# A change to a kernel

A Trainium2 kernel in Tile. Each change is traced through the code before it is run; then its result is given, and at the end why.

## The inputs

From the reference program:

~~~python
D_MODEL = 1024
BATCH = 1
SEQ = 256
DEPTH = 1
MEM_LEN = 256
MEM_HEADS = 4
MEM_HEAD_DIM = D_MODEL // MEM_HEADS
A_HEADS = 8
A_HEAD_DIM = 64
A_WIDTH = A_HEADS * A_HEAD_DIM
MOBA_BLOCK = 256
MOBA_TOPK = 3
B_HEADS = 4
B_QK_DIM = 64
B_V_DIM = 2 * B_QK_DIM
B_QK_WIDTH = B_HEADS * 2 * B_QK_DIM
B_WIDTH = B_HEADS * B_V_DIM
MIX_WIDTH = A_WIDTH + B_WIDTH
IN_WIDTH = 3 * A_WIDTH + 2 * B_QK_WIDTH + B_WIDTH
IN_SPLITS = [A_WIDTH, 2 * A_WIDTH, 3 * A_WIDTH, 3 * A_WIDTH + B_QK_WIDTH, 3 * A_WIDTH + 2 * B_QK_WIDTH]
N_ATT_HEADS = A_HEADS + B_HEADS
REL_BUCKETS = 32
REL_MAX_DIST = 128
D_FF = -(-8 * D_MODEL // (3 * 256)) * 256
Q_BLOCK = 128
EPS = 1e-6
NEG_INF = -1e30
DEPTH_2 = 2
HEAD_DIM = 64
ATTN_Q_HEADS = 8
ATTN_KV_HEADS = 2
ATTN_GROUP = ATTN_Q_HEADS // ATTN_KV_HEADS
WINDOW = 128
ATTN_BLOCK = 128
ROPE_THETA = 10000.0
ATTN_WIDTH = ATTN_Q_HEADS * HEAD_DIM
KV_WIDTH = ATTN_KV_HEADS * HEAD_DIM
CONV_WIDTH = D_MODEL // 2
SHORT_CONV_K = 3
GLA_HEADS = 4
def setup_inputs(seed=0):
    out = dict(first_inputs(seed))
    for name, value in second_inputs(seed + 1).items():
        if name != "x":
            out[name + "_2"] = value
    return out
def setup_inputs(seed=0):
    import zlib
    import numpy as np
    out = dict(_drawn_inputs(seed))
    spreads = {}
    factors = {'moba_out_g': 3.037,
     'diff_subln_g': 3.437,
     'cross_norm_g': 8.0,
     'mem_norm_g': 8.0,
     'ffn_norm_g': 3.022,
     'ffn_conv_b_2': 3.083,
     'ple_norm_2': 5.677,
     'hy_q_norm_2': 8.0,
     'hy_k_norm_2': 8.0,
     'gla_gate_bias_2': 2.961,
     'gla_o_norm_2': 3.019,
     'hy_sinks_2': 6.493}
    for name, (base, spread) in spreads.items():
        noise = np.random.default_rng([zlib.crc32(name.encode()), seed]).standard_normal(out[name].shape)
        drawn = base * np.exp(spread * noise) if base else spread * noise
        out[name] = __import__('jax').numpy.asarray(drawn.astype(out[name].dtype))
    for name, factor in factors.items():
        out[name] = (out[name] * factor).astype(out[name].dtype)
    return out
~~~

## The kernel

This version passes the check below. Parts that the changes do not touch are left out, as marked.

~~~python
import math
from contextlib import ExitStack
import numpy as np
import concourse.bass as bass
import concourse.tile as tile
from concourse import mybir
from concourse._compat import with_exitstack
F32 = mybir.dt.float32
F32R = mybir.dt.float32r
I32 = mybir.dt.int32
AF = mybir.ActivationFunctionType
ALU = mybir.AluOpType
AX = mybir.AxisListType
PSUM = bass.MemoryType.PSUM
DRAM = bass.MemoryType.DRAM
P = 128
D = 1024
S = 256
DFF = 2816
EPS = 1e-6
NEG = -1e30
LAMBDA_INIT = 0.8 - 0.6 * math.exp(-0.3 * 0)
MAGIC = 12582912.0
# ... lines 24 to 26 left out
LEVELS = (64, 32, 16, 8, 4, 2, 1)
# ... lines 28 to 30 left out
    tri = (t[None, :] >= t[:, None]).astype(np.float32) / 16.0
    win = np.where(np.concatenate([t[None, :] > t[:, None], t[None, :] <= t[:, None]], 1), 0.0, NEG).astype(np.float32)
    lvl = np.zeros((P, len(LEVELS), 64), np.int32)
# ... lines 34 to 48 left out
def body(ctx: ExitStack, tc: tile.TileContext, a, out):
    nc = tc.nc
    const = ctx.enter_context(tc.tile_pool(name="const", bufs=1))
    wp = ctx.enter_context(tc.tile_pool(name="wp", bufs=3))
    s4 = ctx.enter_context(tc.tile_pool(name="s4", bufs=22))
    t2 = ctx.enter_context(tc.tile_pool(name="t2", bufs=10))
    sm = ctx.enter_context(tc.tile_pool(name="sm", bufs=3))
    ps = ctx.enter_context(tc.tile_pool(name="ps", bufs=4, space=PSUM))
    pa = ctx.enter_context(tc.tile_pool(name="pa", bufs=3, space=PSUM))
    po = ctx.enter_context(tc.tile_pool(name="po", bufs=1, space=PSUM))
    dr = ctx.enter_context(tc.tile_pool(name="dr", bufs=1, space=DRAM))
    uid = [0]
    def nm(p):
        uid[0] += 1
        return f"{p}{uid[0]}"
    def T4(dt=F32):
        return s4.tile([P, 1024], dt, tag="s4", name=nm("a"))
    def T4k(dt=F32):
        return T4(dt).rearrange("p (k t) -> p k t", k=4)
    def T2(dt=F32):
        return t2.tile([P, 512], dt, tag="t2", name=nm("t"))
    def SM(n, tag):
        return sm.tile([P, n], F32, tag=tag, name=nm(tag))
    def BM():
        return ps.tile([P, 512], F32, tag="mm", name=nm("mm"))
    def BA():
        return pa.tile([P, 512], F32, tag="at", name=nm("at"))
    def BO():
        return po.tile([P, 512], F32, tag="ob", name=nm("ob"))
    def bc(ap, shape):
        return ap.to_broadcast(shape)
    small = nc.gpsimd.dma_start
    ident = const.tile([P, P], F32, name="ident")
    nc.sync.dma_start(ident, a["c_ident"])
    def vec(ap):
        return ap.rearrange("(k p) -> k p", p=P)
    def row_bcast(ap, n):
        return ap.rearrange("(o n) -> o n", o=1).to_broadcast([P, n])
    def columns(dst, aps, dma=small):
        raw, o = const.tile([P, P], F32, tag="rows", bufs=4, name=nm("rows")), 0
        for ap in aps:
            dma(raw[o:o + ap.shape[0], :], ap)
            o += ap.shape[0]
        def finish():
            b = BA()
            nc.tensor.transpose(b[:, :o], raw[:o, :], ident[:o, :o])
            nc.vector.tensor_copy(dst, b[:, :o])
        return finish
    gain = {}
    def gains(items, dma=small):
        tl = const.tile([P, sum(ap.shape[0] for _, ap in items)], F32, name=nm("gain"))
        o = 0
        for n, ap in items:
            gain[n] = tl[:, o:o + ap.shape[0]]
            o += ap.shape[0]
        return columns(tl, [ap for _, ap in items], dma)
    ones = const.tile([P, P], F32, name="ones")
    nc.gpsimd.memset(ones, 1.0)
    warm = const.tile([P, 1], F32, name="warm")
    def table(func):
        nc.scalar.activation(warm, ones[:, :1], func)
    table(AF.Sqrt)
    XT = const.tile([P, 8, S], F32, name="XT")
    xin = a["x"][0].rearrange("(t p) d -> p t d", p=P)
    xtok = [T4().rearrange("p (t d) -> p t d", t=2) for _ in range(2)]
    nc.sync.dma_start(xtok[0], xin[:, :, :512])
    gains([("mix", vec(a["mix_norm_g"][0]))], nc.sync.dma_start)()
    tri = const.tile([P, P], F32, name="tri")
    win = const.tile([P, S], F32, name="win")
    lvl = const.tile([P, len(LEVELS), 64], I32, name="lvl")
    gmoba = const.tile([P, 512], F32, name="gmoba")
    gsub = const.tile([P, P], F32, name="gsub")
    ggla = const.tile([P, 256], F32, name="ggla")
    gq = const.tile([P, 64], F32, name="gq")
    gk = const.tile([P, 64], F32, name="gk")
    FC = const.tile([P, 2, 4, 44], F32, name="FC")
    plan = []
    def plan_F(groups, k0s=(0, 4), nk=8):
        for k0 in k0s:
            for cols in groups:
                segs, o = [], 0
                for src, c0, wd in cols:
                    segs.append((src, k0, c0, wd, o))
                    o += wd
                plan.append((segs, min(4, nk - k0), o))
    def plan_T(src, c0, W, nk=8):
        plan_F([[(src, c0, W)]], range(0, nk, 4), nk)
    def plan_all():
        def one(src, c0):
            plan_F([[(src, c0, 512)]])
        def both(src, order=(0, 4)):
            plan_F([[(src, 0, 512)], [(src, 512, 512)]], order)
        def ffn(up, gate0, down):
            for j in range(0, DFF, 256):
                plan_F([[(gate0[0], gate0[1] + j, 256), (up[0], up[1] + j, 256)]])
            for half in range(2):
                plan_F([[(down, half * 512, 512)]], range(0, 22, 4), 22)
        src = a["w_in"][0]
# ... lines 147 to 156 left out
        src = a["hy_w_in_2"][0]
# ... lines 158 to 174 left out
    raws, parts = {}, {}
    loads, copies, splits = [0], [0, 0], [0, 0]
    def load(part=None):
        c = loads[0]
        if c == len(plan):
            return
        segs, nk, W = plan[c]
        if part in (None, 0):
            raws[c] = wp.tile([P, 4, 512], F32, tag="wr", name=nm("wr"))
        if part in (None, 3):
            loads[0] += 1
        for src, k0, c0, wd, o in segs:
            if part is not None:
                c0, wd, o = c0 + part * P, P, part * P
            nc.sync.dma_start(
                raws[c][:, :nk, o:o + wd],
                src[k0 * P:(k0 + nk) * P, c0:c0 + wd].rearrange("(k p) c -> p k c", p=P),
            )
    def split_first(f):
        if f == 0:
            parts[0] = tuple(wp.tile([P, 4, 512], F32R, tag=g, name=nm(g)) for g in ("wh", "wl"))
        split(*(z[:, :, f * P:(f + 1) * P] for z in (raws[0], *parts[0])))
        if f == 3:
            copies[0] = splits[0] = 1
            load()
    def step(at):
        c, k = at
        at[:] = [c, k + 1] if k + 1 < plan[c][1] else [c + 1, 0]
        return c, k, plan[c][2]
    def copy_next():
        if copies[0] < len(plan):
            c, k, W = step(copies)
            if k == 0:
                parts[c] = tuple(wp.tile([P, 4, 512], F32R, tag=g, name=nm(g)) for g in ("wh", "wl"))
            nc.scalar.copy(parts[c][0][:, k, :W], raws[c][:, k, :W])
    def split_next():
        if splits[0] < len(plan):
            if copies == splits:
                copy_next()
            c, k, W = step(splits)
            wh, wl = parts[c]
            nc.vector.tensor_sub(wl[:, k, :W], raws[c][:, k, :W], wh[:, k, :W])
            if splits[1] == 0:
                load()
    use = [0]
    def take():
        use[0] += 1
        return parts[use[0] - 1]
    lag = [0.0]
    def ease(n):
        lag[0] = min(lag[0] + n, 5)
    def ahead(q):
        i = use[0] - 1
        if i == 0:
            return
        cum = [sum(x[1] for x in plan[:c]) for c in (i + 2, i + 3)]
        goal = cum[0] + (q + 1) * (cum[1] - cum[0]) // 4 - max(4 - i, 0) - int(lag[0])
        lag[0] = max(lag[0] - 0.34, 0)
        while sum(x[1] for x in plan[:splits[0]]) + splits[1] < goal:
            split_next()
            if copies == splits and splits[1]:
                copy_next()
    def split(src, hi, lo):
        nc.scalar.copy(hi, src)
        nc.vector.tensor_sub(lo, src, hi)
    later = []
    def after(n, f):
        later.append([n, f])
    def quarter():
        for x in list(later):
            x[0] -= 1
            if x[0] <= 0:
                later.remove(x)
                x[1]()
    def flush():
        while later:
            quarter()
    side = []
    def tick():
        while side:
            try:
                next(side[0])
                return
            except StopIteration:
                side.pop(0)
    def drain():
        while side:
            tick()
    def group_F(h, groups=1, k0s=(0, 4), nk=8, done=None, late=0):
        banks = [[BM() for _ in range(2)] for _ in range(groups)]
        n, tot = [[0, 0] for _ in range(groups)], nk * 6
        for k0 in k0s:
            if groups > 1 and k0 != k0s[0]:
                drain()
            kn = min(4, nk - k0)
            for g in range(groups):
                wh, wl = take()
                for f in range(4):
                    ahead(f)
                    b = f // 2
                    dst = banks[g][b][:, (f % 2) * S:(f % 2) * S + S]
                    for k in range(kn):
                        hi, lo = h[k0 + k]
                        for w, x in ((wh, hi), (wh, lo), (wl, hi)):
                            nc.tensor.matmul(dst, w[:, k, f * P:(f + 1) * P], x, start=n[g][b] == 0, stop=n[g][b] == tot - 1)
                            n[g][b] += 1
                    quarter()
                    if f % 2 and done and k0 == k0s[-1]:
                        if late:
                            after(late, lambda i=2 * g + b, bank=banks[g][b]: done(i, bank))
                        else:
                            done(2 * g + b, banks[g][b])
                    tick()
        return banks
    def group_T(h, W, nk=8):
# ... lines 290 to 307 left out
    def new_h():
        hs = []
        for _ in range(2):
            hi, lo = T4k(F32R), T4k(F32R)
            hs += [(hi[:, k, :], lo[:, k, :]) for k in range(4)]
        return hs
    def transposes(src, kp):
        b = v3(BA(), 2)
        for j in range(2):
            for t in range(2):
                nc.tensor.transpose(b[:, j, t * P:(t + 1) * P], src[:, t, (kp * 2 + j) * P:(kp * 2 + j + 1) * P], ident)
        return b
    def trans_in(src, h, half, kp, gn):
        b, k0 = transposes(src, kp), half * 4 + kp * 2
        for j in range(2):
            nc.scalar.activation(h[k0 + j][0], b[:, j, :], AF.Copy, scale=gn[:, k0 + j:k0 + j + 1])
        for j in range(2):
            nc.vector.scalar_tensor_tensor(h[k0 + j][1], b[:, j, :], gn[:, k0 + j:k0 + j + 1], h[k0 + j][0], ALU.mult, ALU.subtract)
    def sumsq(src, ss, half):
        for t in range(2):
            junk = T2()
            nc.scalar.activation(junk, src[:, t, :], AF.Square, accum_out=ss[:, half * 2 + t:half * 2 + t + 1])
    def rsqrt_mean(ss, n, width, tag=None, r=None):
        v, q = SM(n, "v"), SM(n, "q")
        r = SM(n, tag) if r is None else r
        nc.vector.tensor_scalar(v, ss, 1.0 / width, EPS, ALU.mult, ALU.add)
        nc.scalar.activation(q, v, AF.Sqrt)
        nc.vector.reciprocal(r, q)
        nc.vector.tensor_mul(q, r, r)
        nc.vector.tensor_mul(q, q, v)
        nc.vector.tensor_scalar(q, q, -0.5, 1.5, ALU.mult, ALU.add)
        nc.vector.tensor_mul(r, r, q)
        return r
    def rstd_of(ss, tag):
        s = SM(2, "ssum")
        nc.vector.tensor_add(s, ss[:, 0:2], ss[:, 2:4])
        return rsqrt_mean(s, 2, D, tag)
    def row_tile(tag="rbc"):
        return sm.tile([P, S], F32, tag=tag, bufs=2, name=nm(tag))
    def row_scale(r, rb):
        b = BA()
        for t in range(2):
            dg = T2()
            nc.vector.tensor_scalar(dg[:, :P], ident, r[:, t:t + 1], None, ALU.mult)
            nc.tensor.matmul(b[:, t * P:(t + 1) * P], ones, dg[:, :P], start=True, stop=True)
        nc.vector.tensor_copy(rb, b[:, :S])
    def squares(scale=None):
        acc, end = T2(), []
        def square(i):
# ... lines 357 to 369 left out
        def total():
            b = BA()
            for t in range(2):
                for i, z in enumerate((acc[:, :S], end[0][:, :S], end[0][:, S:])):
                    nc.tensor.matmul(b[:, t:t + 1], z[:, t * P:(t + 1) * P], ones[:, :1], start=i == 0, stop=i == 2)
            return b[:, :2]
        return square, total
    def add_in(i, bank):
        xs = XT[:, 2 * i:2 * i + 2, :].rearrange("p k t -> p (k t)")
        nc.vector.tensor_add(xs, bank, xs)
    def split_x(h, i, g):
        for k in (2 * i, 2 * i + 1):
            hi, lo = h[k]
            nc.scalar.activation(hi, XT[:, k, :], AF.Copy, scale=g[:, k:k + 1])
            nc.vector.scalar_tensor_tensor(lo, XT[:, k, :], g[:, k:k + 1], hi, ALU.mult, ALU.subtract)
    def residual(h, nk, then, order=(0, 4)):
        def done(i, bank):
            ease(1 if nk == 8 else 2)
            add_in(i, bank)
            then(i)
            if i == 1:
                table(AF.Sqrt)
        if nk == 8:
            group_F(h, 2, order, nk, done=done)
        else:
            for half in range(2):
                group_F(h, 1, range(0, nk, 4), nk, done=lambda i, b: done(half * 2 + i, b))
    def norm_hook(g):
        h = new_h()
        square, total = squares()
        def hook(i):
            split_x(h, i, g)
            square(i)
        return h, total, hook
    def norm_rest(total, rows=True, at=(4, 7)):
        rs, rbc = SM(2, "rs"), row_tile() if rows else None
        after(at[0], lambda: rsqrt_mean(total(), 2, D, r=rs))
        if rows:
            after(at[1], lambda: row_scale(rs, rbc))
        return rs, rbc
    def v3(b, n):
        return b.rearrange("p (j t) -> p j t", j=n)
    def rb2(rb, n=2):
        return rb.unsqueeze(1).to_broadcast([P, n, S])
    h, ss = new_h(), SM(4, "ss")
    load(0)
    load(1)
    nc.sync.dma_start(xtok[1], xin[:, :, 512:])
    load(2)
    load(3)
    load()
    load()
    tab = const.tile([64, 12], F32, name="tab")
    nc.gpsimd.memset(tab[32:33], NEG)
    oneh, lamr = T2(), T2()
    small(tab[:32], a["rel_bias_table"])
    small(oneh[:33, :384], a["c_onehot"])
    small(lamr[:, :256], row_bcast(a["diff_lambda"][0].rearrange("a b -> (a b)"), 256))
    rs, rbc = SM(2, "rs"), row_tile()
    def x_in(i):
        b = transposes(xtok[i // 2], i % 2)
        nc.vector.tensor_copy(XT[:, 2 * i:2 * i + 2, :], b)
        split_x(h, i, gain["mix"])
    x_in(0)
    x_in(1)
    split_first(0)
    def start():
        for f in (1, 2, 3):
            split_first(f)
            if f > 1:
                x_in(f)
            yield
        for _ in range(4):
            split_next()
        for half in range(2):
            sumsq(xtok[half], ss, half)
        s = SM(2, "ssum")
        nc.vector.tensor_add(s, ss[:, 0:2], ss[:, 2:4])
        rsqrt_mean(s, 2, D, r=rs)
        yield
        yield
        yield
        row_scale(rs, rbc)
        yield
        bias_rows()
        yield
        more_gains()
        yield
        lambdas()
    side.append(start())
    bias = []
    def bias_rows():
        rb_ps = BA()
        nc.tensor.matmul(rb_ps[:12, :384], tab[:33, :], oneh[:33, :384], start=True, stop=True)
        rrow = T2()
        nc.vector.tensor_scalar(rrow[:12, :384], rb_ps[:12, :384], 8.0, None, ALU.mult)
        for g in range(3):
            skew = dr.tile([4, P, 384], F32, name=nm("skew"))
            small(skew, rrow[4 * g:4 * g + 4, :384].unsqueeze(1).to_broadcast([4, P, 384]))
            bias.append(T4k())
            small(bias[g], bass.AP(skew.tensor, skew.offset + 127, [[383, P], [P * 384, 4], [1, S]]))
    small(gmoba, row_bcast(a["moba_out_g"][0], 512))
    small(gsub, row_bcast(a["diff_subln_g"][0], P))
    more_gains = gains([("mem", vec(a["mem_norm_g"][0])), ("cross", vec(a["cross_norm_g"][0])), ("ffn", vec(a["ffn_norm_g"][0])),
           ("fin", vec(a["final_norm_g"]))]
          + [(f"{k}{i}", vec(a[f"{k}_norm_2"][i])) for i in range(2) for k in ("mix", "ffn", "ple")]
          + [("hyc", a["hy_conv_w_2"][0].rearrange("t (k p) -> (t k) p", p=P))])
    def scaled(dst, bank, rb, n, scale=None):
        if scale is None:
            nc.vector.tensor_mul(dst, v3(bank, n), rb2(rb, n))
        else:
            nc.vector.scalar_tensor_tensor(dst, v3(bank, n), scale, rb2(rb, n), ALU.mult, ALU.mult)
    def proj_F(h, rb, scale=None, late=0):
        o = T4k()
        group_F(h, done=lambda b, bank: scaled(o[:, 2 * b:2 * b + 2, :], bank, rb, 2, scale), late=late)
        return o
    def proj_T(h, W, r):
        banks = group_T(h, W)
        o = T4()[:, :2 * W].rearrange("p (t w) -> p t w", t=2)
        for t in range(2):
            nc.scalar.activation(o[:, t, :], banks[t][:, :W], AF.Copy, scale=r[:, t:t + 1])
        return o
    def half_rows(tl, hd):
        return tl[(hd % 2) * 64:(hd % 2) * 64 + 64, hd // 2, :]
    def scores(t, heads, qf, kf, bf, init, nmx, sums):
        n = S if t else P
        per = 512 // n
        heads = sorted(heads, key=lambda x: x % 2)
        outs = {}
        for h0 in range(0, len(heads), per):
            hs = heads[h0:h0 + per]
            b = BA()
            for j, hd in enumerate(hs):
                nc.tensor.matmul(b[:, j * n:(j + 1) * n], qf(hd)[:, t * P:(t + 1) * P], kf(hd)[:, :n],
                                 start=True, stop=True)
            lg = T2()
            for j, hd in enumerate(hs):
                nc.vector.tensor_tensor_reduce(
                    lg[:, j * n:(j + 1) * n], b[:, j * n:(j + 1) * n], bf(hd)[:, S - n:], -0.125,
                    init(hd), ALU.add, ALU.min, nmx[:, hd:hd + 1])
            for j, hd in enumerate(hs):
                nc.scalar.activation(lg[:, j * n:(j + 1) * n], lg[:, j * n:(j + 1) * n], AF.Exp, scale=-1.0,
                                     bias=nmx[:, hd:hd + 1], accum_out=sums[:, hd:hd + 1])
                outs[hd] = lg[:, j * n:(j + 1) * n]
        return outs
    def probs_T(t, probs):
        nb = 2 if t else 1
        per = 4 // nb
        heads, outs = list(probs), {}
        for h0 in range(0, len(heads), per):
            hs = heads[h0:h0 + per]
            b = BA()
            for j, hd in enumerate(hs):
                for s in range(nb):
                    c = (j * nb + s) * P
                    nc.tensor.transpose(b[:, c:c + P], probs[hd][:, s * P:(s + 1) * P], ident)
            pt, n = T2(), len(hs) * nb * P
            nc.scalar.copy(pt[:, :n], b[:, :n])
            for j, hd in enumerate(hs):
                outs[hd] = [pt[:, (j * nb + s) * P:(j * nb + s + 1) * P] for s in range(nb)]
        return outs
    def trans_out(src, hs, t):
        b = v3(BA(), 4)
        for k in range(4):
            nc.tensor.transpose(b[:, k, :], src[:, k * P:(k + 1) * P], ident)
        hi, lo = hs
        split(b, hi[:, :, t * P:(t + 1) * P], lo[:, :, t * P:(t + 1) * P])
    def attend(score, mid, vf, dv, post, dst):
        def pv(ob, pts):
            for hd, blocks in pts.items():
                for s, pt in enumerate(blocks):
                    nc.tensor.matmul(ob[:, hd * dv:(hd + 1) * dv], pt, vf(hd, s), start=s == 0, stop=s == len(blocks) - 1)
        st = [(SM(8, "nmx"), SM(8, "sums"), SM(8, "rc")) for _ in range(2)]
        lo, hi, al = range(4), range(4, 8), range(8)
        e0 = score(1, lo, st[1])
        yield
        yield
        e1 = score(1, hi, st[1])
        yield
        m0 = mid(1, lo, e0, st[1])
        yield
        p0 = probs_T(1, m0)
        yield
        m1 = mid(1, hi, e1, st[1])
        yield
        p1 = probs_T(1, m1)
        yield
        e2 = score(0, al, st[0])
        yield
        ob = BO()
        pv(ob, p0)
        yield
        m2 = mid(0, al, e2, st[0])
        pv(ob, p1)
        yield
        o1 = post(1, st[1], ob)
        yield
        p2 = probs_T(0, m2)
        yield
        yield
        trans_out(o1, dst, 1)
        ob = BO()
        pv(ob, p2)
        yield
        o0 = post(0, st[0], ob)
        yield
        yield
        yield
        trans_out(o0, dst, 0)
    def head_norm(o3, nh, width, extra, tag):
        s = SM(nh, tag + "s")
        for i in range(nh):
            junk = T2()
            nc.scalar.activation(junk[:, :width], o3[:, i, :], AF.Square, accum_out=s[:, i:i + 1])
        r = rsqrt_mean(s, nh, width, tag)
        if extra != 1.0:
            nc.vector.tensor_scalar(r, r, extra, None, ALU.mult)
        return r
    nlam = const.tile([P, 1], F32, name="nlam")
    def lambdas():
        lv = lamr[:, :256].rearrange("p (a b c) -> p a b c", a=2, b=2)
        lp = lamr[:, 256:384].rearrange("p (a c) -> p a c", a=2)
        nc.vector.tensor_mul(lp, lv[:, :, 0, :], lv[:, :, 1, :])
        lsum = SM(2, "lsum")
        nc.vector.tensor_reduce(lsum, lp, AX.X, ALU.add)
        nc.scalar.activation(lsum, lsum, AF.Exp)
        nc.vector.scalar_tensor_tensor(nlam, lsum[:, 1:2], -LAMBDA_INIT, lsum[:, 0:1], ALU.add, ALU.subtract)
    qa = proj_F(h, rbc, late=2)
    ka = proj_F(h, rbc)
    va = proj_T(h, 512, rs)
    drain()
    mixA = (T4k(F32R), T4k(F32R))
    def moba_post(t, st, ob):
        nmx, sums, rc = st
        nc.vector.reciprocal(rc, sums)
        o = T2()
        nc.vector.tensor_mul(o.rearrange("p (h d) -> p h d", h=8), v3(ob, 8), bc(rc.unsqueeze(2), [P, 8, 64]))
        junk, s1 = T2(), SM(1, "s1")
        nc.scalar.activation(junk, o, AF.Square, accum_out=s1)
        r1 = rsqrt_mean(s1, 1, 512, "r1")
        nc.vector.scalar_tensor_tensor(o, o, r1, gmoba, ALU.mult, ALU.mult)
        return o
# ... lines 612 to 617 left out
    for half in range(2):
# ... lines 619 to 621 left out
    hm, ssm, rsm, rbm = new_h(), SM(4, "ssm"), SM(2, "rsm"), row_tile("rbm")
    def memory():
        for half in range(2):
            for kp in range(2):
                trans_in(memt[half], hm, half, kp, gain["mem"])
                yield
            sumsq(memt[half], ssm, half)
        s = SM(2, "ssum")
        nc.vector.tensor_add(s, ssm[:, 0:2], ssm[:, 2:4])
        rsqrt_mean(s, 2, D, r=rsm)
        yield
        yield
        row_scale(rsm, rbm)
    side.append(memory())
    vb = proj_T(h, 512, rs)
    drain()
    mixB = (T4k(F32R), T4k(F32R))
    def diff_mid(t, hs, e, st):
        nmx, sums, rc = st
        a0, n = hs[0], len(hs)
        nc.vector.reciprocal(rc[:, a0:a0 + n], sums[:, a0:a0 + n])
        pd = {}
        for hd in range(a0 // 2, (a0 + n) // 2):
            m0, m1 = 2 * hd, 2 * hd + 1
            nc.vector.tensor_scalar(e[m1], e[m1], rc[:, m1:m1 + 1], nlam, ALU.mult, ALU.mult)
            nc.vector.scalar_tensor_tensor(e[m0], e[m0], rc[:, m0:m0 + 1], e[m1], ALU.mult, ALU.add)
            pd[hd] = e[m0]
        return pd
    def diff_post(t, st, ob):
        o3 = v3(ob, 4)
        r4 = head_norm(o3, 4, P, 1.0 - LAMBDA_INIT, "r4")
        o = T2()
        nc.vector.tensor_mul(v3(o, 4), o3, bc(r4.unsqueeze(2), [P, 4, P]))
        nc.vector.tensor_mul(v3(o, 4), v3(o, 4), bc(gsub.unsqueeze(1), [P, 4, P]))
        return o
    side.append(attend(
        lambda t, hs, st: scores(t, hs, lambda x: half_rows(qb, x), lambda x: half_rows(kb, x),
                                 lambda x: bias[2][:, x // 2, :], lambda x: 3e38, st[0], st[1]),
        diff_mid, lambda x, s: vb[:, s, x * P:(x + 1) * P], P, diff_post, mixB))
    KT = [proj_F(hm, rbm, late=0 if c else 2) for c in range(2)]
    V = [proj_T(hm, 512, rsm) for _ in range(2)]
    drain()
    mix = [(tl[0][:, k, :], tl[1][:, k, :]) for tl in (mixA, mixB) for k in range(4)]
    h, total, hook = norm_hook(gain["cross"])
    residual(mix, 8, hook)
    rs, rbc = norm_rest(total)
    oc = [(T4k(F32R), T4k(F32R)) for _ in range(2)]
    def cross(c, q):
        nmx, sums, rc = SM(4, "cn"), SM(4, "cs"), SM(4, "cr")
        def score(hd):
            sb = v3(BA(), 2)
            for t in range(2):
# ... lines 674 to 684 left out
        def norm(hd, pr):
            for t in range(2):
                i = 2 * hd + t
                nc.vector.tensor_scalar(pr[:, t * S:(t + 1) * S], pr[:, t * S:(t + 1) * S], rc[:, i:i + 1], None, ALU.mult)
        def pT(pr):
            b = BA()
            for s in range(2):
                for t in range(2):
                    nc.tensor.transpose(b[:, (s * 2 + t) * P:(s * 2 + t + 1) * P], pr[:, (t * 2 + s) * P:(t * 2 + s + 1) * P], ident)
            pt = T2()
            nc.scalar.copy(pt, b)
            return pt
        def pv(hd, pt):
            ob = v3(BA(), 2)
            for k in range(2):
                for s in range(2):
                    nc.tensor.matmul(ob[:, k, :], V[c][:, s, hd * S + k * P:hd * S + (k + 1) * P], pt[:, s * S:(s + 1) * S],
                                     start=s == 0, stop=s == 1)
            split(ob, oc[c][0][:, 2 * hd:2 * hd + 2, :], oc[c][1][:, 2 * hd:2 * hd + 2, :])
# ... lines 704 to 724 left out
    rs, rbc = norm_rest(total)
    def new_gu():
        tiles = [(T4k(F32R), T4k(F32R)) for _ in range(6)]
        return tiles, [(tiles[k // 4][0][:, k % 4, :], tiles[k // 4][1][:, k % 4, :]) for k in range(22)]
    def put_pair(p, tiles, j):
        hi, lo = tiles[j // 4]
        k = j % 4
        split(v3(p, 2), hi[:, k:k + 2, :], lo[:, k:k + 2, :])
    tiles, gu = new_gu()
    for j in range(0, 22, 2):
        g = T2()
        def glu(b, bank, j=j, g=g):
            if b == 0:
                scaled(v3(g, 2), bank, rbc, 2)
                nc.scalar.activation(g, g, AF.Silu)
            else:
                u = T2()
                scaled(v3(u, 2), bank, rbc, 2)
                nc.vector.tensor_mul(u, u, g)
                put_pair(u, tiles, j)
        group_F(h, done=glu, late=0 if j else 2)
    small(win, a["c_win"])
    pos_i = const.tile([P, 2], I32, name="pos_i")
    small(pos_i, a["positions_2"][0].rearrange("(t p) -> p t", p=P))
    freq = const.tile([P, 32], F32, name="freq")
# ... lines 750 to 752 left out
    sink = const.tile([P, 8], F32, name="sink")
    small(sink, row_bcast(a["hy_sinks_2"][0], 8))
    pos = const.tile([P, 2], F32, name="pos")
    nsink = const.tile([P, 8], F32, name="nsink")
    halfpi = const.tile([P, 1], F32, name="halfpi")
    nc.gpsimd.memset(halfpi, math.pi / 2)
    cosn = const.tile([P, 2, 32], F32, name="cosn")
    sinn = const.tile([P, 2, 32], F32, name="sinn")
# ... lines 761 to 784 left out
        nc.scalar.activation(cosn, ang, AF.Sin, scale=-1.0, bias=halfpi)
    side.append(tables())
    gcomb = const.tile([P, 8], F32, name="gcomb")
# ... lines 788 to 790 left out
    def hook_both(i):
        hook(i)
        square(i)
    residual(gu, 22, hook_both)
    rt, rbc = SM(2, "rt"), row_tile()
    def norm_twice():
        rs, rs2, rq, rbf = SM(2, "rs"), SM(2, "rs2"), SM(2, "rq"), row_tile("rbm")
        def stats():
            rsqrt_mean(total(), 2, D, r=rs)
            b = total2()
            nc.vector.tensor_mul(rq, rs, rs)
            nc.vector.tensor_mul(rq, rq, b)
            rsqrt_mean(rq, 2, D, r=rs2)
            nc.vector.tensor_mul(rt, rs, rs2)
        def scale(k):
            nc.vector.scalar_tensor_tensor(XT[:, k, :], XT[:, k, :], gain["fin"][:, k:k + 1], rbf, ALU.mult, ALU.mult)
        after(4, stats)
# ... lines 808 to 821 left out
    qT = T4k()
    kT = T2().rearrange("p (k t) -> p k t", k=2)
    def rotate():
        rots = []
        for t in range(2):
# ... lines 827 to 835 left out
            yield
            nc.vector.tensor_mul(q3[:, :8], q3[:, :8], bc(gq.unsqueeze(1), [P, 8, 64]))
            nc.vector.tensor_mul(q3[:, 8:], q3[:, 8:], bc(gk.unsqueeze(1), [P, 2, 64]))
            r3 = rot.rearrange("p (h d) -> p h d", h=10)
            cb_, sb_ = bc(cosn[:, t:t + 1, :], [P, 10, 32]), bc(sinn[:, t:t + 1, :], [P, 10, 32])
            x1, x2 = q3[:, :, :32], q3[:, :, 32:]
            for u, (p, q, op) in enumerate(((x1, x2, ALU.subtract), (x2, x1, ALU.add))):
                yield
                tmp = T2()[:, :320].rearrange("p (h d) -> p h d", h=10)
# ... lines 845 to 849 left out
            for u in range(2):
                nc.vector.tensor_copy(kd[:, :, u, :], r3[:, 8:10, :])
            rots.append((rot, kd))
            yield
        for t in range(2):
            rot, kd = rots[t]
            b = v3(BA(), 4)
            for k in range(4):
                nc.tensor.transpose(b[:, k, :], rot[:, k * P:(k + 1) * P], ident)
            nc.vector.tensor_copy(qT[:, :, t * P:(t + 1) * P], b)
            b = BA()[:, :S].rearrange("p (k t) -> p k t", k=2)
            for k in range(2):
                nc.tensor.transpose(b[:, k, :], kd[:, k].rearrange("p u d -> p (u d)"), ident)
            nc.vector.tensor_copy(kT[:, :, t * P:(t + 1) * P], b)
            yield
    def swa_post(t, st, ob):
        nmx, sums, rc = st
        es = SM(8, "es")
        nc.vector.tensor_add(es, sink, nmx)
        nc.scalar.activation(es, es, AF.Exp)
        nc.vector.tensor_add(es, es, sums)
        nc.vector.reciprocal(rc, es)
        o = T2()
        nc.vector.tensor_mul(o.rearrange("p (h d) -> p h d", h=8), v3(ob, 8), bc(rc.unsqueeze(2), [P, 8, 64]))
        return o
    mixA = (T4k(F32R), T4k(F32R))
    mixB = (T4k(F32R), T4k(F32R))
    side.append(rotate())
    side.append(attend(
        lambda t, hs, st: scores(t, hs, lambda x: half_rows(qT, x),
                                 lambda x: kT[(x % 2) * 64:(x % 2) * 64 + 64, x // 4, :],
                                 lambda x: win, lambda x: nsink[:, x:x + 1], st[0], st[1]),
        lambda t, hs, e, st: {x: e[x] for x in hs},
        lambda x, s: vs[:, s, (x // 4) * 64:(x // 4) * 64 + 64], 64, swa_post, mixA))
    pt0 = T2().rearrange("p (t d) -> p t d", t=2)
    small(pt0, a["p_2"][0, 0].rearrange("(t p) d -> p t d", p=P))
    cc = proj_F(h, rbc)
    cx = proj_F(h, rbc)
    nc.vector.tensor_mul(cc, cc, cx)
    cy = cx
    for k in range(4):
        wc = [gain["hyc"][:, 4 * i + k:4 * i + k + 1] for i in range(3)]
        nc.scalar.activation(cy[:, k, :], cc[:, k, :], AF.Copy, scale=wc[2])
        nc.vector.scalar_tensor_tensor(cy[:, k, 1:], cc[:, k, :S - 1], wc[1], cy[:, k, 1:], ALU.mult, ALU.add)
        nc.vector.scalar_tensor_tensor(cy[:, k, 2:], cc[:, k, :S - 2], wc[0], cy[:, k, 2:], ALU.mult, ALU.add)
    nc.vector.tensor_mul(cy, cy, rb2(rbc, 4))
    def conv_out(b, bank):
        c2 = cy[:, 2 * b:2 * b + 2, :]
        nc.vector.tensor_mul(c2, v3(bank, 2), c2)
        split(c2, mixB[0][:, 2 * b:2 * b + 2, :], mixB[1][:, 2 * b:2 * b + 2, :])
    group_F(h, done=conv_out)
    mix = [(tl[0][:, k, :], tl[1][:, k, :]) for tl in (mixA, mixB) for k in range(4)]
    def ple_prep(pt):
        hi, lo = T2(F32R).rearrange("p (k t) -> p k t", k=2), T2(F32R).rearrange("p (k t) -> p k t", k=2)
        b = v3(BA(), 2)
        for k in range(2):
            for t in range(2):
                nc.tensor.transpose(b[:, k, t * P:(t + 1) * P], pt[:, t, k * P:(k + 1) * P], ident)
        split(b, hi, lo)
        return [(hi[:, k, :], lo[:, k, :]) for k in range(2)]
    def ple_proj(i, h):
        pp = [T4(), T4()]
        for c in range(2):
            banks = group_F(h, 1, (0,), 2)[0] if i == 0 else group_T(h, 512, 2)
            for t in range(2):
                nc.scalar.copy(pp[c][:, t * 512:(t + 1) * 512] if i == 0 else pp[t][:, c * 512:(c + 1) * 512], banks[t])
        return pp
    def conv_ffn(i, mixh, pt, order, nxt_gain):
        ph = ple_prep(pt)
        g = gain[f"ffn{i}"]
        h, total, hook = norm_hook(g)
        residual(mixh, 8, hook, order)
        drain()
        flush()
        rs, rbc = norm_rest(total, at=(8, 11))
        pp = ple_proj(i, ph)
        hn = []
        def normed(k):
            if k % 4 == 0:
                hn.append((T4k(F32R), T4k(F32R)))
            xn = T2()
            for j in range(2):
                nc.vector.scalar_tensor_tensor(xn[:, j * S:(j + 1) * S], XT[:, k + j, :], g[:, k + j:k + j + 1],
                                               rbc, ALU.mult, ALU.mult)
            split(v3(xn, 2), *(tl[:, k % 4:k % 4 + 2, :] for tl in hn[k // 4]))
        for k in range(0, 8, 2):
            after(4 + k // 2, lambda k=k: normed(k))
        tiles, gu = new_gu()
        for j in range(0, 22, 2):
            cv = [T2(), T2()]
            if j == 2:
                h = [(hi[:, k, :], lo[:, k, :]) for hi, lo in hn for k in range(4)]
            def conv(b, bank, j=j, cv=cv):
                if j == 0:
                    zs = T2()
                    scaled(v3(zs, 2), bank, rbc, 2)
                    bank = zs
                for q in range(2):
                    f = j + q + 22 * b
                    sl = slice(q * S, (q + 1) * S)
                    nc.scalar.activation(cv[b][:, sl], bank[:, sl], AF.Identity, scale=FC[:, i, 2, f:f + 1], bias=FC[:, i, 3, f:f + 1])
                for q in range(2):
                    f = j + q + 22 * b
                    z, y = bank[:, q * S:(q + 1) * S], cv[b][:, q * S:(q + 1) * S]
                    nc.vector.scalar_tensor_tensor(y[:, 1:], z[:, :S - 1], FC[:, i, 1, f:f + 1], y[:, 1:], ALU.mult, ALU.add)
                    nc.vector.scalar_tensor_tensor(y[:, 2:], z[:, :S - 2], FC[:, i, 0, f:f + 1], y[:, 2:], ALU.mult, ALU.add)
                if b == 0:
                    after(1, lambda: nc.scalar.activation(cv[0], cv[0], AF.Gelu))
                else:
                    nc.vector.tensor_mul(cv[1], cv[1], cv[0])
                    after(1, lambda: put_pair(cv[1], tiles, j))
            group_F(h, done=conv, late=0 if j else 2)
        flush()
        h, total, hook = norm_hook(gain[f"ple{i}"])
        residual(gu, 22, hook)
        rs, rbc = norm_rest(total, nxt_gain is not None)
        if nxt_gain is not None:
            h2, total2, hook2 = norm_hook(nxt_gain)
            def done(b, bank):
                g = T2()
                scaled(v3(g, 2), bank, rbc, 2)
                nc.scalar.activation(g, g, AF.Sigmoid)
                nc.vector.tensor_mul(g, g, pp[b // 2][:, (b % 2) * 512:(b % 2) * 512 + 512])
                add_in(b, g)
                hook2(b)
            for c in range(2):
                group_F(h, done=lambda b, bank, c=c: done(2 * c + b, bank), late=0 if c else 2)
            return h2, total2
        xo = [T4(), T4()]
        def back():
            for t in range(2):
                for c in range(2):
                    b = v3(BA(), 4)
                    for k in range(4):
                        nc.tensor.transpose(b[:, k, :], XT[:, c * 4 + k, t * P:(t + 1) * P], ident)
                    nc.scalar.copy(v3(xo[t][:, c * 512:(c + 1) * 512], 4), b)
                    yield
        side.append(back())
        for c0, W in ((0, 512), (512, 256), (768, 256)):
            banks = group_T(h, W)
            drain()
            for t in range(2):
                g = T2()[:, :W]
                xs = xo[t][:, c0:c0 + W]
                nc.scalar.activation(g, banks[t][:, :W], AF.Sigmoid, scale=rs[:, t:t + 1])
                nc.vector.tensor_mul(g, g, pp[t][:, c0:c0 + W])
                nc.vector.tensor_add(xs, xs, g)
                nc.sync.dma_start(out[0, t * P:(t + 1) * P, c0:c0 + W], xs)
    h, total = conv_ffn(0, mix, pt0, (4, 0), gain["mix1"])
    rs, rbc = norm_rest(total)
    small(tri, a["c_tri"])
    small(ggla, row_bcast(a["gla_o_norm_2"][0], 256))
    small(lvl, a["c_lvl"])
    gub = T2()
    small(gub[:16, :], a["gla_w_gate_up_2"][0])
    small(gub[16:17, :], a["gla_gate_bias_2"])
    gw = a["gla_w_in_2"][0]
    glr = T2()[:, :S]
    nc.gpsimd.memset(glr[:32], 1.0)
    def thin(dt=F32):
        return T2(dt)[:, :128].rearrange("p (k c) -> p k c", k=8)
    graw, gwh, gwl = thin(), thin(F32R), thin(F32R)
    small(graw, gw[:, 2048:2064].rearrange("(k p) c -> p k c", p=P))
    split(graw, gwh, gwl)
    b = BA()
    for k in range(8):
        hi, lo = h[k]
        for i, (w, x) in enumerate(((gwh, hi), (gwh, lo), (gwl, hi))):
            nc.tensor.matmul(b[:16, :S], w[:, k, :], x, start=k == 0 and i == 0, stop=k == 7 and i == 2)
    after(7, lambda: nc.vector.tensor_mul(glr[:16], b[:16, :S], rbc[:16]))
    gT = T4k()
    def decays():
        la, zs = [], []
        for t in range(2):
            z = BA()
            nc.tensor.matmul(z, glr[:17, t * P:(t + 1) * P], gub[:17, :], start=True, stop=True)
            e = T2()
            nc.scalar.activation(e, z, AF.Abs)
            nc.scalar.activation(e, e, AF.Exp, scale=-1.0)
            zs.append((z, e))
        yield
        for z, e in zs:
            w1 = T2()
            nc.vector.tensor_scalar(w1, e, 1.0, None, ALU.add)
            nc.vector.scalar_tensor_tensor(w1, w1, -1.0, e, ALU.add, ALU.subtract)
            nc.vector.scalar_tensor_tensor(w1, z, 0.0, w1, ALU.min, ALU.add)
            nc.scalar.activation(e, e, AF.Ln, bias=1.0)
# ... lines 1037 to 1052 left out
    def halves(tl, w):
        v = tl.rearrange("p k t -> p (k t)").rearrange("p (n u w) -> p n u w", u=2, w=w)
        return v[:, :, 0, :], v[:, :, 1, :]
    def second(ap, w):
        return ap.rearrange("p h (n u w) -> p h n u w", u=2, w=w)[:, :, :, 1, :]
    def level(w):
        E = T4k()
# ... lines 1060 to 1062 left out
        mid = bc(g0[:, :, w - 1:w], [P, n, w])
# ... lines 1064 to 1073 left out
    def gram(w, E):
        for t in range(2) if w < 128 else (None,):
            b = v3(BA(), 4)
            for hd in range(4):
                z = (E[:, hd, :P], E[:, hd, P:]) if t is None else (E[:, hd, t * P:(t + 1) * P],) * 2
                nc.tensor.matmul(b[:, hd, :], z[0], z[1], start=True, stop=True)
            if t is None:
                nc.scalar.copy(v3(Sx, 4), b)
                continue
            m = lvl[:, LEVELS.index(w), :].rearrange("p (n w) -> p n w", w=w)
            nc.vector.copy_predicated(second(v3(St[t], 4), w), m.unsqueeze(1).to_broadcast([P, 4, 64 // w, w]), second(b, w))
# ... lines 1085 to 1106 left out
    mixB = (T4k(F32R), T4k(F32R))
# ... lines 1108 to 1139 left out
    mix = [(tl[0][:, k, :], tl[1][:, k, :]) for tl in (mixA, mixB) for k in range(4)]
    conv_ffn(1, mix, pt1, (0, 4), None)
    last = {}
    for ins in list(nc.cur_bb.bb.instructions):
        if ins.engine in last:
            tc.add_manual_dep(ins, last[ins.engine], mybir.DependencyInfo(mybir.DependencyClass.NoSync, mybir.DependencyReason.DATA),
                              reason="trace order")
        last[ins.engine] = ins.name
_INS = [
# ... lines 1149 to 1155 left out
def kernel(**inputs):
# ... lines 1157 to 1162 left out
    for name, arr in host.items():
        arrays[f"in_{name}_dram"] = arr
        aps[name] = nc.dram_tensor(f"in_{name}_dram", arr.shape, mybir.dt.from_np(arr.dtype), kind="ExternalInput").ap()
    out = nc.dram_tensor("out_0_dram", (1, S, D), F32, kind="ExternalOutput").ap()
# ... lines 1167 to 1171 left out
~~~

## The check

Each version is built for the chip and then run in the instruction-level simulator with its race detector on. The run must end, and the outputs must be finite and agree with the reference within bounds. A version can fail by a data race, a semaphore race, a deadlock, NaN or inf, wrong values, a read of memory that it has not written, or a refusal by the build. The simulator fills memory that was never written with NaN and refuses most reads of bytes that still belong to an earlier tile. Tile gives a tile its slot at its first write; tiles of one tag take their slots in the order in which the code first writes them, while other ready work may be reordered; a deadlock over slots is found when the kernel is built.

## Change 1, to the kernel above

~~~diff
--- before.py
+++ after.py
@@ -117,7 +117,6 @@
     win = const.tile([P, S], F32, name="win")
     lvl = const.tile([P, len(LEVELS), 64], I32, name="lvl")
     gmoba = const.tile([P, 512], F32, name="gmoba")
-    gsub = const.tile([P, P], F32, name="gsub")
     ggla = const.tile([P, 256], F32, name="ggla")
     gq = const.tile([P, 64], F32, name="gq")
     gk = const.tile([P, 64], F32, name="gk")
@@ -199,23 +198,22 @@
             load()
     def step(at):
         c, k = at
-        at[:] = [c, k + 1] if k + 1 < plan[c][1] else [c + 1, 0]
-        return c, k, plan[c][2]
+        at[:] = [c, k + 2] if k + 2 < plan[c][1] else [c + 1, 0]
+        return c, slice(k, k + 2), plan[c][2]
     def copy_next():
         if copies[0] < len(plan):
-            c, k, W = step(copies)
-            if k == 0:
+            c, ks, W = step(copies)
+            if ks.start == 0:
                 parts[c] = tuple(wp.tile([P, 4, 512], F32R, tag=g, name=nm(g)) for g in ("wh", "wl"))
-            nc.scalar.copy(parts[c][0][:, k, :W], raws[c][:, k, :W])
+            nc.scalar.copy(parts[c][0][:, ks, :W], raws[c][:, ks, :W])
     def split_next():
-        if splits[0] < len(plan):
-            if copies == splits:
-                copy_next()
-            c, k, W = step(splits)
-            wh, wl = parts[c]
-            nc.vector.tensor_sub(wl[:, k, :W], raws[c][:, k, :W], wh[:, k, :W])
-            if splits[1] == 0:
-                load()
+        if copies == splits:
+            copy_next()
+        c, ks, W = step(splits)
+        wh, wl = parts[c]
+        nc.vector.tensor_sub(wl[:, ks, :W], raws[c][:, ks, :W], wh[:, ks, :W])
+        if splits[1] == 0:
+            load()
     use = [0]
     def take():
         use[0] += 1
@@ -230,7 +228,7 @@
         cum = [sum(x[1] for x in plan[:c]) for c in (i + 2, i + 3)]
         goal = cum[0] + (q + 1) * (cum[1] - cum[0]) // 4 - max(4 - i, 0) - int(lag[0])
         lag[0] = max(lag[0] - 0.34, 0)
-        while sum(x[1] for x in plan[:splits[0]]) + splits[1] < goal:
+        while splits[0] < len(plan) and sum(x[1] for x in plan[:splits[0]]) + splits[1] + 1 < goal:
             split_next()
             if copies == splits and splits[1]:
                 copy_next()
@@ -427,26 +425,31 @@
     small(lamr[:, :256], row_bcast(a["diff_lambda"][0].rearrange("a b -> (a b)"), 256))
     rs, rbc = SM(2, "rs"), row_tile()
     def x_in(i):
-        b = transposes(xtok[i // 2], i % 2)
-        nc.vector.tensor_copy(XT[:, 2 * i:2 * i + 2, :], b)
-        split_x(h, i, gain["mix"])
+        nc.vector.tensor_copy(XT[:, 2 * i:2 * i + 2, :], transposes(xtok[i // 2], i % 2))
     x_in(0)
     x_in(1)
     split_first(0)
+    split_x(h, 0, gain["mix"])
+    split_x(h, 1, gain["mix"])
     def start():
-        for f in (1, 2, 3):
-            split_first(f)
-            if f > 1:
-                x_in(f)
-            yield
-        for _ in range(4):
-            split_next()
-        for half in range(2):
-            sumsq(xtok[half], ss, half)
+        split_first(1)
+        yield
+        split_first(2)
+        x_in(2)
+        sumsq(xtok[0], ss, 0)
+        split_x(h, 2, gain["mix"])
+        yield
+        split_first(3)
+        x_in(3)
+        split_x(h, 3, gain["mix"])
+        yield
+        split_next()
+        sumsq(xtok[1], ss, 1)
+        split_next()
+        yield
         s = SM(2, "ssum")
         nc.vector.tensor_add(s, ss[:, 0:2], ss[:, 2:4])
         rsqrt_mean(s, 2, D, r=rs)
-        yield
         yield
         yield
         row_scale(rs, rbc)
@@ -469,8 +472,7 @@
             bias.append(T4k())
             small(bias[g], bass.AP(skew.tensor, skew.offset + 127, [[383, P], [P * 384, 4], [1, S]]))
     small(gmoba, row_bcast(a["moba_out_g"][0], 512))
-    small(gsub, row_bcast(a["diff_subln_g"][0], P))
-    more_gains = gains([("mem", vec(a["mem_norm_g"][0])), ("cross", vec(a["cross_norm_g"][0])), ("ffn", vec(a["ffn_norm_g"][0])),
+    more_gains = gains([("sub", vec(a["diff_subln_g"][0])), ("mem", vec(a["mem_norm_g"][0])), ("cross", vec(a["cross_norm_g"][0])), ("ffn", vec(a["ffn_norm_g"][0])),
            ("fin", vec(a["final_norm_g"]))]
           + [(f"{k}{i}", vec(a[f"{k}_norm_2"][i])) for i in range(2) for k in ("mix", "ffn", "ple")]
           + [("hyc", a["hy_conv_w_2"][0].rearrange("t (k p) -> (t k) p", p=P))])
@@ -528,13 +530,17 @@
             for j, hd in enumerate(hs):
                 outs[hd] = [pt[:, (j * nb + s) * P:(j * nb + s + 1) * P] for s in range(nb)]
         return outs
-    def trans_out(src, hs, t):
+    def trans_out(src, hs, t, g=None):
         b = v3(BA(), 4)
         for k in range(4):
             nc.tensor.transpose(b[:, k, :], src[:, k * P:(k + 1) * P], ident)
-        hi, lo = hs
-        split(b, hi[:, :, t * P:(t + 1) * P], lo[:, :, t * P:(t + 1) * P])
-    def attend(score, mid, vf, dv, post, dst):
+        hi, lo = (z[:, :, t * P:(t + 1) * P] for z in hs)
+        if g is None:
+            split(b, hi, lo)
+        else:
+            nc.scalar.activation(hi, b, AF.Copy, scale=g)
+            nc.vector.scalar_tensor_tensor(lo, b, g, hi, ALU.mult, ALU.subtract)
+    def attend(score, mid, vf, dv, post, dst, g=None):
         def pv(ob, pts):
             for hd, blocks in pts.items():
                 for s, pt in enumerate(blocks):
@@ -567,7 +573,7 @@
         p2 = probs_T(0, m2)
         yield
         yield
-        trans_out(o1, dst, 1)
+        trans_out(o1, dst, 1, g)
         ob = BO()
         pv(ob, p2)
         yield
@@ -575,7 +581,7 @@
         yield
         yield
         yield
-        trans_out(o0, dst, 0)
+        trans_out(o0, dst, 0, g)
     def head_norm(o3, nh, width, extra, tag):
         s = SM(nh, tag + "s")
         for i in range(nh):
@@ -652,12 +658,11 @@
         r4 = head_norm(o3, 4, P, 1.0 - LAMBDA_INIT, "r4")
         o = T2()
         nc.vector.tensor_mul(v3(o, 4), o3, bc(r4.unsqueeze(2), [P, 4, P]))
-        nc.vector.tensor_mul(v3(o, 4), v3(o, 4), bc(gsub.unsqueeze(1), [P, 4, P]))
         return o
     side.append(attend(
         lambda t, hs, st: scores(t, hs, lambda x: half_rows(qb, x), lambda x: half_rows(kb, x),
                                  lambda x: bias[2][:, x // 2, :], lambda x: 3e38, st[0], st[1]),
-        diff_mid, lambda x, s: vb[:, s, x * P:(x + 1) * P], P, diff_post, mixB))
+        diff_mid, lambda x, s: vb[:, s, x * P:(x + 1) * P], P, diff_post, mixB, gain["sub"]))
     KT = [proj_F(hm, rbm, late=0 if c else 2) for c in range(2)]
     V = [proj_T(hm, 512, rsm) for _ in range(2)]
     drain()
@@ -856,11 +861,11 @@
             b = v3(BA(), 4)
             for k in range(4):
                 nc.tensor.transpose(b[:, k, :], rot[:, k * P:(k + 1) * P], ident)
-            nc.vector.tensor_copy(qT[:, :, t * P:(t + 1) * P], b)
+            nc.scalar.copy(qT[:, :, t * P:(t + 1) * P], b)
             b = BA()[:, :S].rearrange("p (k t) -> p k t", k=2)
             for k in range(2):
                 nc.tensor.transpose(b[:, k, :], kd[:, k].rearrange("p u d -> p (u d)"), ident)
-            nc.vector.tensor_copy(kT[:, :, t * P:(t + 1) * P], b)
+            nc.scalar.copy(kT[:, :, t * P:(t + 1) * P], b)
             yield
     def swa_post(t, st, ob):
         nmx, sums, rc = st
@@ -883,10 +888,14 @@
         lambda x, s: vs[:, s, (x // 4) * 64:(x // 4) * 64 + 64], 64, swa_post, mixA))
     pt0 = T2().rearrange("p (t d) -> p t d", t=2)
     small(pt0, a["p_2"][0, 0].rearrange("(t p) d -> p t d", p=P))
-    cc = proj_F(h, rbc)
-    cx = proj_F(h, rbc)
-    nc.vector.tensor_mul(cc, cc, cx)
-    cy = cx
+    rbc2 = row_tile("rbm")
+    nc.vector.tensor_mul(rbc2, rbc, rbc)
+    cc = proj_F(h, rbc2)
+    def conv_in(b, bank):
+        c2 = cc[:, 2 * b:2 * b + 2, :]
+        nc.vector.tensor_mul(c2, v3(bank, 2), c2)
+    group_F(h, done=conv_in)
+    cy = T4k()
     for k in range(4):
         wc = [gain["hyc"][:, 4 * i + k:4 * i + k + 1] for i in range(3)]
         nc.scalar.activation(cy[:, k, :], cc[:, k, :], AF.Copy, scale=wc[2])
@@ -914,6 +923,17 @@
             for t in range(2):
                 nc.scalar.copy(pp[c][:, t * 512:(t + 1) * 512] if i == 0 else pp[t][:, c * 512:(c + 1) * 512], banks[t])
         return pp
+    small(tri, a["c_tri"])
+    small(ggla, row_bcast(a["gla_o_norm_2"][0], 256))
+    small(lvl, a["c_lvl"])
+    def thin(dt=F32):
+        return T2(dt)[:, :128].rearrange("p (k c) -> p k c", k=8)
+    gw = a["gla_w_in_2"][0]
+    thins = []
+    def gate_weights():
+        thins.extend((thin(), thin(F32R), thin(F32R)))
+        small(thins[0], gw[:, 2048:2064].rearrange("(k p) c -> p k c", p=P))
+        after(4, lambda: split(*thins))
     def conv_ffn(i, mixh, pt, order, nxt_gain):
         ph = ple_prep(pt)
         g = gain[f"ffn{i}"]
@@ -933,14 +953,14 @@
                                                rbc, ALU.mult, ALU.mult)
             split(v3(xn, 2), *(tl[:, k % 4:k % 4 + 2, :] for tl in hn[k // 4]))
         for k in range(0, 8, 2):
-            after(4 + k // 2, lambda k=k: normed(k))
+            after(6 + k, lambda k=k: normed(k))
         tiles, gu = new_gu()
         for j in range(0, 22, 2):
             cv = [T2(), T2()]
-            if j == 2:
+            if j == 4:
                 h = [(hi[:, k, :], lo[:, k, :]) for hi, lo in hn for k in range(4)]
             def conv(b, bank, j=j, cv=cv):
-                if j == 0:
+                if j < 4:
                     zs = T2()
                     scaled(v3(zs, 2), bank, rbc, 2)
                     bank = zs
@@ -964,6 +984,7 @@
         residual(gu, 22, hook)
         rs, rbc = norm_rest(total, nxt_gain is not None)
         if nxt_gain is not None:
+            gate_weights()
             h2, total2, hook2 = norm_hook(nxt_gain)
             def done(b, bank):
                 g = T2()
@@ -997,24 +1018,15 @@
                 nc.sync.dma_start(out[0, t * P:(t + 1) * P, c0:c0 + W], xs)
     h, total = conv_ffn(0, mix, pt0, (4, 0), gain["mix1"])
     rs, rbc = norm_rest(total)
-    small(tri, a["c_tri"])
-    small(ggla, row_bcast(a["gla_o_norm_2"][0], 256))
-    small(lvl, a["c_lvl"])
     gub = T2()
     small(gub[:16, :], a["gla_w_gate_up_2"][0])
     small(gub[16:17, :], a["gla_gate_bias_2"])
-    gw = a["gla_w_in_2"][0]
     glr = T2()[:, :S]
     nc.gpsimd.memset(glr[:32], 1.0)
-    def thin(dt=F32):
-        return T2(dt)[:, :128].rearrange("p (k c) -> p k c", k=8)
-    graw, gwh, gwl = thin(), thin(F32R), thin(F32R)
-    small(graw, gw[:, 2048:2064].rearrange("(k p) c -> p k c", p=P))
-    split(graw, gwh, gwl)
     b = BA()
     for k in range(8):
         hi, lo = h[k]
-        for i, (w, x) in enumerate(((gwh, hi), (gwh, lo), (gwl, hi))):
+        for i, (w, x) in enumerate(((thins[1], hi), (thins[1], lo), (thins[2], hi))):
             nc.tensor.matmul(b[:16, :S], w[:, k, :], x, start=k == 0 and i == 0, stop=k == 7 and i == 2)
     after(7, lambda: nc.vector.tensor_mul(glr[:16], b[:16, :S], rbc[:16]))
     gT = T4k()
~~~

### Trace

1. Hunks in order.
 - `gsub` (const, [P,P]) is dropped.
 - `step`, `copy_next`, `split_next` and `ahead` move two k-planes per call (tags wr, wh, wl, 3 slots each).
 - `x_in` and `start` reorder `split_x`, `sumsq` and the first splits (XT, h, ss, T2, BA).
 - `more_gains` gains one row, "sub".
 - `trans_out` and `attend` take `g`; `diff_post` loses a multiply.
 - The qT and kT evacuations move to ScalarE.
 - `rbc2` (tag rbm, 2 slots) and `conv_in` replace `cx`; `cy` is a fresh T4k.
 - The tri, ggla and lvl loads and the thin gate weights move earlier (three T2).
 - `normed` fires later, and h switches at j == 4.

2. Does the step of two skip or overrun planes? `plan_F` stores `min(4, nk - k0)`. With nk = 8 that is 4, 4. With nk = 22 it is 4, 4, 4, 4, 4, 2. With nk = 2 it is 2. For 4: `[c,0]`, `[c,2]`, `[c+1,0]`, with slices 0:2 and 2:4. For 2: slice 0:2, then the next chunk. `load` fills `[:, :nk]`, so every copied plane was loaded. No odd count is printed; `plan_all` is partly left out, but the printed helpers only get 2, 8 or 22 here.

3. Is a chunk fully split when `take` hands it out? Let G be the largest goal so far. The old loop stopped at s = G. The new one stops at the smallest even s with s + 1 >= G: G if even, G - 1 if odd. Chunk ends are even sums, so s reaches an end E exactly when G >= E, as before. The `lag` arithmetic is untouched. Numbers: i = 1 with chunks of 4 has cum = 12, 16; goals at q = 0..3 are 10, 11, 12, 13; s goes 10, 10, 12, 12. Chunk 2 ends at 12, so it is ready for the next `take`. A middle trip, i = 10, q = 3, lag 1.3: cum = 48, 52, goal 51, s = 50 >= 48. At the tail, `splits[0] < len(plan)` ends the loop, replacing the guard removed from `split_next`; its other printed caller is `start`, at chunk 1.

4. Can a copy run into a weight slot whose matmuls are traced later? During chunk i, s stays at or below cum of i + 3, so the newest tile is chunk i + 2, which takes the slot of i - 1. The lookahead copy needs `splits[1]` nonzero, so it stays inside that chunk. Chunk i - 1 has all its matmuls traced. The refill fires when `splits[1] == 0`, after the last reads of that raw slot. No cycle arises with the per-engine trace-order chain.

5. First group. Before it, `x_in(0)`, `x_in(1)`, `split_first(0)` and `split_x` of 0 and 1 give h[0..3] and columns 0:128. The tick after f = 0 runs `split_first(1)`. The tick after f = 1 gives part 2 and h[4,5]. The tick after f = 2 gives part 3 and h[6,7]. The tick after f = 3 calls `split_next` twice, which is all of chunk 1. Chunk 1 has k0 = 4 and reads h[4..7]: written.

6. Is `rbc` ready for the first `scaled`? Tick 5 sums ss after both `sumsq` calls (ticks 2 and 4) and runs `rsqrt_mean`. Tick 6 is empty and tick 7 runs `row_scale`. The late=2 callback registered at quarter 6 fires in quarter 8, after tick 7. Closed.

7. "sub" gain. Row total: 1 + 8·4 + 2·3·8 + 12 = 93, within 128 raw rows; the transpose uses `ident[:93, :93]`. `vec` of 128 values gives one row, so the column holds g[p] on partition p. `gain["sub"]` is filled by `more_gains()` at tick 9, inside the first projections and before the drain that precedes the attention. In `trans_out`, block k is head k with its 128 dims on partitions, so scaling by `g` equals the removed broadcast multiply. `scalar_tensor_tensor(lo, b, g, hi, ...)` has one PSUM tensor input, b; the Trainium skill's PSUM page allows VectorE at most one, and pointer scalars do not count. Outputs are SBUF. Other callers get `g=None` and the old split.

8. qT and kT copies: ScalarE reads PSUM and writes SBUF, legal by the same page. Readers come later in trace and Tile orders them.

9. Does `tensor_mul(rbc2, rbc, rbc)` read `rbc` before it is written? Before, its first printed use in this stretch was quarter 6 of `cc`; now it is at the start. The writer sits in the left-out lines of `norm_twice`. `after(4, stats)` produces `rt`, and the left-out lines also yield the projections that `rotate` and `vs` need, a place with room for many quarters. The printed lines do not show a late write, so this stays an open but small doubt.

10. rbm slots: `rbm`, `rbf`, `rbc2` are three tiles over two slots. The memory `rbm` has its last readers in the KT projections, long before. Arithmetic: cc = bank1·r², then times bank2, equal to (bank1·r)(bank2·r). `proj_F` has late 0, so both halves of `cc` exist before `conv_in` touches them. `conv_in` reads one PSUM bank and one SBUF tile. `cc` and `cy` are two T4, as `cc` and `cx` were.

11. Later `normed`. In layer 0 `ple_proj` runs 2 × 4 = 8 quarters, so `row_scale`, set for 11, fires 3 quarters into the FFN. `normed` fires at 6, 8, 10, 12. Groups j = 0 and 2 span quarters 1–16, and h is rebuilt after 16 with both `hn` pairs filled. Groups 0 and 2 use the unnormalised h, and `j < 4` scales both by `rbc`. In j = 0, `conv` fires at quarter 8 or later, after quarter 3. For layer 1 the quarters lie in the left-out `group_T`; the delay only moves `normed` later, and the 16-quarter window is in `group_F`.

12. Slots there. s4 through j = 2: h 4, hn 4, pp 2, gu pair 2 = 12 of 22. Later, hn has been freed by the down projection or still counts: 4 + 2 + 12 + 4 = 22, as before. T2: cv 4, zs 2, xn 1, about 7 of 10.

13. Thin weights. `gate_weights` comes after `norm_rest`; the split fires at quarter 4 of 16, so `thins[1]` and `thins[2]` are written before the gate matmuls. T2 live: three thins, the old acc and end until quarter 4, then two thins plus the new acc, end, g and temporaries, under 10 as far as printed (`squares` is partly left out). Together with `gub` and `glr` two thins are live, where before it came to three. tri, ggla and lvl are const tiles written once, earlier.

14. Weighing. No printed line leads to a fault. The riskiest new access is the early read of `rbc` for `rbc2`, whose writer is unseen. For the weight stream the riskiest is the looser goal, closed by even chunk ends: `splits[1] + 1 < goal` reaches an even end exactly when the old test did. The forecast is a pass.

Verdict before the run: it passes the check (chance of passing: 86 in 100).

### Result

The version passed the check.

## Why change 1 passed

A near version read memory that it had not written, or went out of bounds:

~~~text
RuntimeError: Attempt to read data for sbuf tensor rbc17_128 (id: 34) accessed memory that's uninitialized
~~~

From that version to this one:

~~~diff
--- before.py
+++ after.py
@@ -453,5 +453,4 @@
         yield
         yield
-        yield
         row_scale(rs, rbc)
         yield
~~~

The most fragile place is the start-up order in `start`. The first projection is `qa = proj_F(h, rbc, late=2)`, and its first `scaled` reads `rbc`. In `group_F` each quarter runs `quarter()`, then any registration of `done`, then `tick()`. With two chunks of four quarters, `done` for bank 0 is registered in quarter 6 by `after(late, ...)`. Its count drops to 1 in quarter 7 and to 0 in quarter 8, so it runs before tick 8.

In the passing version the parts of `start` fall as follows: tick 4 holds the two `split_next` calls and `sumsq(xtok[1], ss, 1)`, tick 5 `rsqrt_mean(s, 2, D, r=rs)`, tick 6 nothing, and tick 7 `row_scale(rs, rbc)`. The write is thus traced one step before the read. The change adds a `yield` ahead of the sum and removes one after it, so tick 7 is kept, as in the kernel before.

The near version has one more `yield`, which puts `row_scale` in tick 8, after `scaled` in quarter 8. The message names `rbc17_128`. Counting the `nm` calls gives number 17 to this first `row_tile()`, so the tile is certain; the reading instruction is likely the first `scaled`. The rule is the check's refusal to read unwritten memory, applied to the order the code traces.

On a chip. No chip run of this version is shown, and a pass in the simulator leaves that open.

The trace in hindsight. The forecast was right. Step 6 decided it: it placed `row_scale` in tick 7 and the late callback in quarter 8, the one-tick margin that the near version loses. Step 14 names the early `rbc` read for `rbc2` as the riskiest access, although the margin of step 6 was the tighter printed one. The pass settles step 9's open doubt for the simulator: `rbc` is written before `nc.vector.tensor_mul(rbc2, rbc, rbc)`. Steps 2, 9, 11 and 13 rested partly on left-out lines (`plan_all`, `norm_twice`, `group_T`, `squares`).

To carry over. When a generator driven by `tick()` gains or loses a `yield`, number its parts and compare the tick of each write with the quarter in which a delayed callback reads it, remembering that `quarter()` runs before `tick()`.
